# A change to a kernel

A Trainium2 kernel in raw Bass. Each change is traced through the code before it is run; then its result is given, and at the end why.

## The inputs

From the reference program:

~~~python
D_MODEL = 1024
BATCH = 1
SEQ = 256
DEPTH = 2
MLA_HEADS = 8
QK_NOPE_DIM = 64
QK_ROPE_DIM = 32
QK_HEAD_DIM = QK_NOPE_DIM + QK_ROPE_DIM
V_HEAD_DIM = 64
Q_LORA_RANK = 384
KV_LORA_RANK = 256
ROPE_THETA = 10000.0
Q_BLOCK = 128
RWKV_HEAD_DIM = 64
RWKV_HEADS = 4
RWKV_WIDTH = RWKV_HEADS * RWKV_HEAD_DIM
DECAY_LORA = 64
AAA_LORA = 64
GATE_LORA = 128
MV_LORA = 32
GN_EPS = 64e-5
CONV_WIDTH = 256
CONV_K = 3
D_FF = 4 * D_MODEL
N_BRANCH = 3
NORM_EPS = 1e-6
GATE_COLS = N_BRANCH * D_MODEL
MLA_COLS = Q_LORA_RANK + KV_LORA_RANK + QK_ROPE_DIM
RWKV_COLS = 3 * RWKV_WIDTH + DECAY_LORA + AAA_LORA + GATE_LORA
CONV_COLS = 3 * CONV_WIDTH
IN_COLS = GATE_COLS + MLA_COLS + RWKV_COLS + CONV_COLS
DEPTH_2 = 4
N_MIXERS = 4
N_CONV_LAYERS = (DEPTH_2 + 3) // 4
N_HGRN_LAYERS = (DEPTH_2 + 2) // 4
N_MLSTM_LAYERS = (DEPTH_2 + 1) // 4
N_SB_LAYERS = DEPTH_2 // 4
D_FF_2 = 2816
FFN_CONV = 3
CONV_WIDTH_2 = 31
HGRN_EXPAND = 128
HGRN_HEADS = D_MODEL // HGRN_EXPAND
def setup_inputs(seed=0):
    out = dict(first_inputs(seed))
    for name, value in second_inputs(seed + 1).items():
        if name != "x":
            out[name + "_2"] = value
    return out
def setup_inputs(seed=0):
    import zlib
    import numpy as np
    out = dict(_drawn_inputs(seed))
    spreads = {}
    factors = {'mla_q_a_norm': 8.0,
     'mla_kv_a_norm': 4.709,
     'mla_q_norm': 7.91,
     'mla_k_norm': 8.0,
     'rwkv_w2': 4.899,
     'rwkv_a0': 3.551,
     'rwkv_k_k': 3.542,
     'rwkv_k_a': 2.685,
     'rwkv_ln_w': 3.17,
     'rwkv_ln_b': 7.543,
     'rwkv_v_mu': 3.002,
     'rwkv_v0': 6.682,
     'ffn_conv_b_2': 6.168,
     'cc_b_pw1_2': 8.0,
     'cc_dw_b_2': 8.0,
     'cc_ln_g_2': 8.0,
     'cc_ln_b_2': 25.398,
     'cc_b_pw2_2': 8.0,
     'hg_lb_logits_2': 8.0,
     'hg_norm_g_2': 8.0,
     'ml_conv_b_2': 8.0,
     'ml_w_gates_2': 7.732,
     'ml_norm_g_2': 7.789,
     'ml_skip_2': 8.0}
    for name, (base, spread) in spreads.items():
        noise = np.random.default_rng([zlib.crc32(name.encode()), seed]).standard_normal(out[name].shape)
        drawn = base * np.exp(spread * noise) if base else spread * noise
        out[name] = jnp.asarray(drawn.astype(out[name].dtype))
    for name, factor in factors.items():
        out[name] = (out[name] * factor).astype(out[name].dtype)
    return out
~~~

## The kernel

This version passes the check below. Parts that the changes do not touch are left out, as marked.

~~~python
from contextlib import ExitStack, contextmanager
import numpy as np
import concourse.bass as bass
from concourse import mybir
F32 = mybir.dt.float32
I32 = mybir.dt.int32
F32R = mybir.dt.float32r
ALU = mybir.AluOpType
ACT = mybir.ActivationFunctionType
AX = mybir.AxisListType
P = 128
T = 256
NT = T // P
D = 1024
KD = D // P
L1 = 2
H_MLA, D_NOPE, D_ROPE, D_V = 8, 64, 32, 64
D_QK = D_NOPE + D_ROPE
R_Q, R_KV = 384, 256
H_RW, D_RW = 4, 64
W_RW = H_RW * D_RW
N_PAIRS = H_RW // 2
DECAY_SCALE = float(np.exp(-0.5))
R_DECAY, R_AAA, R_GATE, R_MV = 64, 64, 128, 32
D_CONV = 256
F1 = 4 * D
OFF_MLA = 3 * D
OFF_RW = OFF_MLA + R_Q + R_KV + D_ROPE
OFF_CONV = OFF_RW + 3 * W_RW + R_DECAY + R_AAA + R_GATE
GN_EPS = 64e-5
RMS_EPS = 1e-6
LN_EPS = 1e-5
ROPE_THETA = 10000.0
L2 = 4
F2 = 2816
KF = F2 // P
TAPS_CC, TAPS_FFN, TAPS_ML = 31, 3, 4
H_HG, C_HG = 8, 32
I_ML, H_ML, D_ML = 2 * D, 4, 512
K_ML = I_ML // P
H_SB, D_SB = 16, 64
ALPHA = (2.0 * L2) ** 0.25
UNIT = 2048
RING = 6
PIECE = 1024
CHUNK = 1024
CHUNKS = 4
# ... lines 48 to 53 stand in the diff
MAGIC = 12582912.0
TWO_PI = 2.0 * np.pi
PI2_HI = 6.28125
PI2_MID = float(np.float32(round((TWO_PI - PI2_HI) * 2**21) / 2**21))
PI2_LO = float(np.float32(TWO_PI - PI2_HI - PI2_MID))
PI = float(np.nextafter(np.float32(np.pi), np.float32(0)))
BIG = 3.0e38
NEG = -1.0e30
H0, OA, OB, OC, WORK = (n * KD * T for n in range(5))
H0_LOW = ARENA - KD * T
V_FIRST = H0_LOW - N_PAIRS * T
class Block:
    def __init__(self, array, lead, rows, cols, diagonal=False, pad=0, k=0):
        self.pad, self.low, self.raw, self.together = pad, 0, False, 0
        self.array, self.lead, self.rows, self.cols, self.diagonal = array, lead, rows, cols, diagonal
        self.height = rows[1] - rows[0]
        self.width = P if diagonal else pad + sum(b - a for a, b in cols)
        self.unit = self.at = 0
        self.ends_unit = False
        self.side = False
        self.tile, self.k, self.starts, self.chunk = 0, k, False, None
class SideUnit(Block):
    def __init__(self, number, quarter):
        lead, self.which = divmod(number, 6)
        super().__init__("ada_w_2", (lead,), (0, P), [(0, UNIT)])
        self.width, self.side, self.ends_unit, self.number, self.quarter = UNIT, True, True, number, quarter
        self.follows = None
    def pieces(self):
        for j in range(UNIT // PIECE):
            yield self.quarter * (UNIT // PIECE) + j, self.which * PIECE, j * PIECE
def with_sides(blocks, numbers):
    out, window = list(blocks), len(blocks) / max(1, len(numbers))
    for n, number in reversed(list(enumerate(numbers))):
        for quarter in reversed(range(4)):
            at = int(window * (n + 0.16 * quarter))
            side = SideUnit(number, quarter)
            side.follows = blocks[at]
            out.insert(out.index(blocks[at]), side)
    return out
def headwise_weights(m):
    blocks = [Block(f"ml_w_{name}_2", (0,), (m * P // 4, (m + 1) * P // 4), None, True) for name in "qkv"]
    for b in blocks:
        b.height, b.raw = P, True
    blocks[0].starts, blocks[0].together = True, 3 * P
    return blocks
def with_raw(blocks, at):
    out = []
    for b in blocks:
        if not b.side and b.k == 0 and b.tile in at:
            out.extend(at[b.tile])
        out.append(b)
    return out
def matrix(array, lead, n_rows, columns, row0=0, step=P, pad=0):
    return [Block(array, lead, (row0 + r, row0 + min(r + step, n_rows)), [c] if isinstance(c, tuple) else c, pad=pad,
                  k=r // step)
            for c in columns for r in range(0, n_rows, step)]
def by_rounds(blocks, together=1):
    tile = -1
    for b in blocks:
        tile += b.k == 0
        b.tile = tile
    first = sorted((b for b in blocks if b.tile < together), key=lambda b: (b.k, b.tile))
    first[0].starts = True
    for b in blocks:
        if b.tile >= together and b.k == 0:
            b.starts = True
    return first + [b for b in blocks if b.tile >= together]
def tiles(start, count, width=P):
    return [(start + i * width, start + (i + 1) * width) for i in range(count)]
def turned(at):
    return [(at, at + D_ROPE), (at + D_ROPE // 2, at + D_ROPE), (at, at + D_ROPE // 2)]
def weight_order():
    g = {}
    ada = iter(range(6 * L2))
    def sides(n):
        return [next(ada) for _ in range(n)]
    for l in range(L1):
        g["mla_in", l] = by_rounds(
            matrix("w_in", (l,), D, tiles(OFF_MLA, (R_Q + R_KV) // P))
            + matrix("w_in", (l,), D, [turned(OFF_MLA + R_Q + R_KV)], pad=D_NOPE), TOGETHER)
# ... lines 134 to 162 left out
    for i in range(L2):
# ... lines 164 to 174 left out
        if i == 2:
            raw = [headwise_weights(m) for m in range(K_ML)]
            g["ml_x", i] = with_raw(by_rounds(matrix("ml_w_up_2", (0,), D, tiles(0, K_ML)), TOGETHER),
                                    {t: raw[t - ML_LAG] for t in range(ML_LAG, K_ML)})
            g["ml_z", i] = with_raw(with_sides(by_rounds(matrix("ml_w_up_2", (0,), D, tiles(I_ML, K_ML))), sides(1)),
                                    {t: raw[K_ML - ML_LAG + t] for t in range(ML_LAG)})
# ... lines 181 to 210 left out
        self.index, self.order, self.unit, self.at, self.width, self.end = index, order, first.unit, first.at, 0, None
# ... lines 212 to 226 left out
                    splits.append(c)
            fresh = False
            b.chunk, c.end, c.width = c, b, b.at + b.width - c.at
    return chunks, splits
class Columns:
    def __init__(self):
        self.n, self.at, self.parts = 0, {}, []
    def add(self, name, array, index, n, rows=P):
        self.at[name] = (self.n, n)
        self.parts.append((array, index, n, rows, self.n))
        self.n += n
def parameter_columns():
    c = Columns()
    for l in range(L1):
        c.add(("attn_norm", l), "attn_norm", (l,), KD)
        c.add(("mlp_norm", l), "mlp_norm", (l,), KD)
        c.add(("q_a", l), "mla_q_a_norm", (l,), R_Q // P)
        c.add(("kv_a", l), "mla_kv_a_norm", (l,), R_KV // P)
        c.add(("q_norm", l), "mla_q_norm", (l,), 1, "turned")
        c.add(("k_norm", l), "mla_k_norm", (l,), 1, "turned")
        c.add(("mu", l), "rwkv_mu", (l,), 8)
        for name in ("w0", "a0", "k_k", "k_a", "r_k", "ln_w", "ln_b"):
            c.add((name, l), "rwkv_" + name, (l,), N_PAIRS)
        if l:
            c.add(("v_mu", l), "rwkv_v_mu", (l - 1,), 1, R_MV)
            c.add(("v0", l), "rwkv_v0", (l - 1,), N_PAIRS)
        c.add(("conv_w", l), "conv_w", (l,), 3 * D_CONV // P)
    c.add("c", "c_2", (0,), KD)
    for i in range(L2):
        c.add(("ada_b", i), "ada_b_2", (i,), 6 * KD)
        for j in range(2):
            c.add(("post_g", i, j), "post_ln_g_2", (i, j), KD)
            c.add(("post_b", i, j), "post_ln_b_2", (i, j), KD)
        c.add(("ffn_w", i), "ffn_conv_w_2", (i,), TAPS_FFN * 2 * KF)
        c.add(("ffn_b", i), "ffn_conv_b_2", (i,), 2 * KF)
    c.add("b_pw1", "cc_b_pw1_2", (0,), 2 * KD)
    c.add("dw_w", "cc_dw_w_2", (0,), TAPS_CC * KD)
    c.add("dw_b", "cc_dw_b_2", (0,), KD)
    c.add("cc_g", "cc_ln_g_2", (0,), KD)
    c.add("cc_b", "cc_ln_b_2", (0,), KD)
    c.add("b_pw2", "cc_b_pw2_2", (0,), KD)
    c.add("lb", "hg_lb_logits_2", (), L2 * KD)
    c.add("hg_norm", "hg_norm_g_2", (0,), 1)
    c.add("ml_w", "ml_conv_w_2", (0,), TAPS_ML * K_ML)
    c.add("ml_b", "ml_conv_b_2", (0,), K_ML)
    c.add("ml_norm", "ml_norm_g_2", (0,), K_ML)
    c.add("ml_skip", "ml_skip_2", (0,), K_ML)
    c.add("b_if", "ml_b_gates_2", (0,), 2, H_ML)
    c.parts.append(("ml_w_gates_2", (0,), 3 * K_ML, None, c.n))
    c.at["w_if"] = (c.n, 3 * K_ML * 2 * H_ML)
    c.n += 3 * K_ML * 2 * H_ML
    return c
N_LEVELS = 7
FIRST = P + 6
def shape_constants():
    i = np.arange(P)
    p, f = i[:, None], i[None, :]
    parts = {
        "ones": np.ones((P, P)),
        **{("eps", e): np.full((P, 1), e) for e in (RMS_EPS, LN_EPS, GN_EPS)},
        "freq": np.zeros((P, 1)),
        "quarter": np.where((p >= D_NOPE) & (p < D_QK), 0.25, 0.0),
        "right_angle": np.where((p >= D_NOPE) & (p < D_QK), np.pi / 2, 0.0),
        "ident": p == f,
        "heads": p // D_RW == f // D_RW,
        "causal_add": np.concatenate([np.zeros((P, P)), np.where(f <= p, 0.0, NEG)], 1),
        "fold": (p % D_ROPE == f % D_ROPE) & (p >= D_NOPE),
        "incl": np.concatenate([p <= f, np.ones((P, P)), p <= f], 1),
        "strict": p < f,
        "strict_add": np.concatenate([np.where(p < f, 0.0, NEG), np.zeros((P, P))], 1),
        "from_here": p >= f,
        "chunk": (p <= f) & (p // C_HG == f // C_HG),
        "sel": np.zeros((P, H_ML * P + 2 * H_ML)),
    }
    for n in range(N_LEVELS):
        w = 1 << n
        parts["level", n] = (p // (2 * w) == f // (2 * w)) & (p % (2 * w) < w) & (f % (2 * w) >= w)
    half = D_ROPE // 2
    for k in range(half):
        parts["freq"][[D_NOPE + k, D_NOPE + half + k, D_QK + half + k], 0] = np.float32(ROPE_THETA ** (-(k * 2.0 / D_ROPE)))
# ... lines 307 to 314 stand in the diff
        n += a.shape[1]
    return at, np.concatenate([np.asarray(a, np.float32) for a in parts.values()], 1)
class Chip:
    def __init__(self, nc, ctx, stream, out, groups, columns, constants, n_units):
        self.out = out
        self.nc, self.stream, self.groups, self.columns, self.constants = nc, stream, groups, columns, constants
        self.n_units = n_units
        def sb(name, n, dt=F32):
            return ctx.enter_context(nc.sbuf_tensor(name, [P, n], dt))
        self.rounded_tensors = {}
        def sb_rounded_too(name, n, cuts=()):
            t = sb(name, n)
            base = nc.sbuf_base - 4 * n
            edges = [0, *cuts, n]
            self.rounded_tensors[t.name] = n, [
                (a, z, nc.alloc_sbuf_tensor_at(f"{name}_rounded_{a}", [P, z - a], F32R, offset=base + 4 * a))
                for a, z in zip(edges, edges[1:])]
            return t
        self.ring = sb_rounded_too("ring", RING * UNIT)
        self.upper = sb_rounded_too("upper", CHUNKS * CHUNK)
        self.x = sb("x", KD * T)
        self.cols = sb("cols", columns.n)
        self.const = sb("const", sum(n for _, n in constants.values()))
        self.ada = sb("ada", L2 * 6 * KD)
        self.ada_sum = sb("ada_sum", PIECE)
        self.small = sb("small", 176)
        self.stat = sb("stat", 8 * T)
        self.cos, self.pos = sb("cos", T), sb("pos", T, I32)
        self.arena = sb_rounded_too("arena", ARENA, ARENA_CUTS)
        self.silu_c = self.small[:, 144:152]
        self.lb, self.lb_rest = self.small[:, 48:56], self.small[:, 56:64]
        self.psum = ctx.enter_context(nc.psum_tensor("psum", [P, 8 * BANK], F32))
        self.semaphores = Semaphores(nc, ctx)
        self.out_written = ctx.enter_context(nc.semaphore("out_written"))
        self.loaded = [ctx.enter_context(nc.semaphore(f"unit_loaded_{i}")) for i in range(RING)]
        self.weights = Weights(self, ctx)
    def col(self, name, k=0, n=1, rows=P):
        at, count = self.columns.at[name]
        assert k + n <= count
        return self.cols[0:rows, at + k:at + k + n]
    def con(self, name, rows=P, cols=None):
        at, n = self.constants[name]
        return self.const[0:rows, at:at + (cols or n)]
    def bank(self, i, n=BANK, rows=P, at=0):
        return self.psum[0:rows, i * BANK + at:i * BANK + at + n]
    def place(self, at, *dims, rows=P):
        n = int(np.prod(dims))
        assert at + n <= ARENA, (at, dims)
        ap = self.arena[0:rows, at:at + n]
        if len(dims) == 2:
            ap = ap.rearrange("p (a b) -> p a b", b=dims[1])
        elif len(dims) == 3:
            ap = ap.rearrange("p (a b c) -> p a b c", b=dims[1], c=dims[2])
        return ap
    def rounded(self, ap):
        pitch, parts = self.rounded_tensors[ap.tensor.name]
        row, col = divmod(ap.offset, pitch)
        a, z, tensor = next(part for part in parts if part[0] <= col < part[1])
        dims = [list(d) for d in ap.ap]
        assert dims[0][0] == pitch and col + sum(step * (n - 1) for step, n in dims[1:]) < z
        dims[0][0] = z - a
        return bass.AP(tensor=tensor, offset=row * (z - a) + col - a, ap=dims)
    def whole(self, ap):
        return self.rounded(ap).bitcast(F32)
    def split(self, upper, lower):
        return self.rounded(upper), self.rounded(lower)
    def load_unit(self, sp, u):
        slot = u % RING
        sp.dma_start(self.ring[:, slot * UNIT:(slot + 1) * UNIT], self.stream[u]).then_inc(self.loaded[slot], 16)
    def weight(self, b):
        at = (b.unit % RING) * UNIT + b.at
        return self.ring[b.low:b.low + b.height, at:at + b.width]
    def wait_loaded(self, eng, unit):
        eng.wait_ge(self.loaded[unit % RING], 16 * (unit // RING + 1))
class Weights:
    def __init__(self, chip, ctx):
        self.chip = chip
        self.chunks, self.splits = cut_chunks(chip.groups)
        signal = lambda name: ctx.enter_context(chip.nc.semaphore(name))
        self.upper_ready, self.lower_ready, self.used = signal("upper_ready"), signal("lower_ready"), signal("chunks_used")
# ... lines 395 to 412 left out
    def refill(self, sp, blocks):
        chip, per = self.chip, UNIT // PIECE
        ended = [(b.unit, self.pieces_taken, (b.number * 4 + b.quarter + 1) * per) if b.side
                 else (b.unit, self.used, b.chunk.index + 1) for b in blocks if b.ends_unit]
        for unit, signal, count in sorted(ended, key=lambda e: e[0]):
            if unit + RING < chip.n_units:
                sp.wait_ge(signal, count)
                chip.load_unit(sp, unit + RING)
    def place(self, c):
        at, to = (c.unit % RING) * UNIT + c.at, (c.order % CHUNKS) * CHUNK
        return self.chip.ring[:, at:at + c.width], self.chip.upper[:, to:to + c.width]
    def parts(self, b):
        at = (b.chunk.order % CHUNKS) * CHUNK + b.at - b.chunk.at
# ... lines 426 to 453 left out
        chip = self.chip
# ... lines 455 to 470 left out
        chip = self.chip
# ... lines 472 to 479 left out
        chip = self.chip
# ... lines 481 to 494 left out
        for at, number in sorted(self.products.items()):
# ... lines 496 to 516 left out
    with chip.nc.Block(no_gpsimd_drain=True) as st.block:
# ... lines 518 to 530 left out
    def __call__(self, ins, done=None):
# ... lines 532 to 549 left out
def project(chip, st, name, nk, epilogue, x=None, rhs=None, per=1, x_ready=None, entry=None, after=None, free=None,
# ... lines 551 to 574 left out
    def _(pe):
        for n, b in enumerate(blocks):
# ... lines 577 to 594 left out
            if split:
                upper, lower = w.parts(b)
# ... lines 597 to 647 left out
def add_and_norm(chip, st, name, nk, x, gain, h, x_ready=None, entry=None):
# ... lines 649 to 651 left out
    total, rstd = chip.stat[:, 2 * T:3 * T], chip.stat[:, 3 * T:4 * T]
# ... lines 653 to 658 left out
        pe.matmul(chip.bank(2, T), ones, total, start=True, stop=False)
# ... lines 660 to 715 left out
    project(chip, st, name, nk, epilogue, x=x, x_ready=x_ready, entry=entry, after=sums if gain else None)
# ... lines 717 to 733 left out
def first_norm(chip, st, gain, h, loaded):
# ... lines 735 to 737 left out
    squares, rstd, zeros = chip.place(OA, KD, T), chip.stat[:, 3 * T:4 * T], chip.stat[:, 0:T]
# ... lines 739 to 840 left out
        project(chip, st, name, nk, store_with_act(dst), rhs=rhs)
# ... lines 842 to 849 left out
def mla_latents(chip, st, l, x_ready, opening=None):
# ... lines 851 to 854 left out
    rstd = chip.stat[:, 2 * T:4 * T]
# ... lines 856 to 937 left out
def mla_branch(chip, l):
# ... lines 939 to 955 left out
    with fused(chip) as st:
# ... lines 957 to 1008 left out
        def _(pe):
# ... lines 1010 to 1023 left out
            for n, b in enumerate(blocks):
                if n == 0 or blocks[n - 1].chunk is not b.chunk:
                    pe.wait_ge(w.lower_ready, b.chunk.order + 1)
                weight, rest = w.parts(b)
# ... lines 1028 to 1071 left out
        stat = lambda ap, g: ap[:, of_group(g)]
# ... lines 1073 to 1109 left out
        def _(dve):
            chain = Chain(dve, dve_chain)
            for g in range(n_groups):
# ... lines 1113 to 1115 left out
                dve.tensor_reduce(stat(top, g), s0[:, of_group(g), :], AX.X, ALU.max)
                chain(dve.tensor_reduce(second(top, g), s1[:, of_group(g), :], AX.X, ALU.max))
                dve.wait_ge(factor_ready, 1)
                dve.scalar_tensor_tensor(stat(shift, g), stat(top, g), -1.0, stat(factor, g), ALU.mult, ALU.mult)
# ... lines 1120 to 1125 left out
            for g in range(n_groups):
                dve.wait_ge(exps_ready, g + 1)
                dve.reciprocal(stat(total, g), stat(total, g))
                chain(dve.reciprocal(second(total, g), second(total, g)))
                dve.tensor_tensor(s0[:, of_group(g), :], s0[:, of_group(g), :], spread(stat(total, g), P), ALU.mult)
# ... lines 1131 to 1166 left out
def rwkv_and_conv(chip, st, l):
# ... lines 1168 to 1186 left out
    regions = lambda at: chip.psum[:, at:at + 1024].rearrange("p (j t) -> p j t", t=P)
    heads = chip.con("heads")
    col = lambda name, p: chip.col((name, l), p)
# ... lines 1190 to 1261 left out
        for name, x, bank in loras:
# ... lines 1263 to 1273 left out
        for name, dst, bias, bank in [("w2", sw, "w0", 0), ("a2", a, "a0", 1)] + [("v2", share, "v0", 2)] * l:
# ... lines 1275 to 1355 left out
        pe.matmul(chip.bank(1), heads, flat(tmp), start=True, stop=True).then_inc(norms_summed, 1)
# ... lines 1357 to 1376 left out
    def conv(pe, count):
        for b in conv_todo[:count]:
# ... lines 1379 to 1381 left out
            upper, lower = w.parts(b)
# ... lines 1383 to 1387 left out
        del conv_todo[:count]
# ... lines 1389 to 1395 left out
    def _(pe):
        pe.wait_ge(gates_ready, len(loras))
        conv(pe, KD)
        for n, (left, right, need) in enumerate(((b_t, a_pad, a_ready), (k_t, a_pad, k_ready),
# ... lines 1400 to 1407 left out
            for j in range(N // 2):
                ins = pe.matmul(chip.psum[:, at + j * T:at + (j + 1) * T], by_chunk(left)[:, j, :],
# ... lines 1410 to 1424 left out
        pe.matmul(chip.bank(7), heads, flat(tmp2), start=True, stop=True).then_inc(bonus_summed, 1)
# ... lines 1426 to 1583 left out
        pe.matmul(chip.bank(1), heads, flat(y), start=True, stop=True).then_inc(mean_ready, 1)
        conv(pe, KD)
        pe.wait_ge(squared, 1)
        pe.matmul(chip.bank(2), heads, flat(y), start=True, stop=True).then_inc(var_ready, 1)
# ... lines 1588 to 1648 left out
        act.activation(flat(rstd), chip.bank(2), ACT.Ln, bias=chip.con(("eps", GN_EPS))).then_inc(root_ready, 1)
# ... lines 1650 to 1695 left out
def merge_branches(chip, st, l, branches_stored):
# ... lines 1697 to 1701 left out
    def gates(block, s, banks, steps):
        @block.scalar
        def _(act):
# ... lines 1705 to 1708 left out
            for i in range(steps):
# ... lines 1710 to 1714 left out
                psum = chip.psum[:, base:base + 3 * BANK].rearrange("p (j t) -> p j t", t=BANK)[:, :, 0:T]
                act.activation(e[i % 2], psum, ACT.Sigmoid).then_inc(s["free"], 1)
# ... lines 1717 to 1748 left out
    relu = [chip.stat[:, b * T:(b + 1) * T] for b in range(2)]
# ... lines 1750 to 1803 left out
def ada_col(chip, i, which, k, n=1):
    at = (i * 6 + which) * KD + k
# ... lines 1806 to 1808 left out
def add_and_center(chip, st, i, j, name, nk, x, x_ready=None, entry=None, bias=None):
# ... lines 1810 to 1813 left out
    scaled = [chip.stat[:, b * T:(b + 1) * T] for b in range(2)]
    total, rstd = chip.stat[:, 2 * T:3 * T], chip.stat[:, 3 * T:4 * T]
# ... lines 1816 to 1826 left out
        pe.matmul(chip.bank(1, T), ones, total, start=True, stop=False)
# ... lines 1828 to 1910 left out
    project(chip, st, name, nk, epilogue, x=x, x_ready=x_ready, entry=entry, after=statistics, free=free)
# ... lines 1912 to 1923 left out
    at = 4 * SLOT + KF * T
# ... lines 1925 to 1994 left out
def conformer(chip, i):
# ... lines 1996 to 2001 left out
    squares, rstd = slot2(chip, 3), chip.stat[:, 3 * T:4 * T]
# ... lines 2003 to 2014 left out
    with fused(chip) as st:
# ... lines 2016 to 2036 left out
        def glu(block, s, banks, steps):
# ... lines 2038 to 2074 left out
            def _(dve):
# ... lines 2076 to 2078 left out
                def take_taps(count):
                    for m, n, pair in todo[state["taps"]:state["taps"] + count]:
# ... lines 2081 to 2103 left out
        def taps(pe, start, count):
            for c in range(start, start + count):
# ... lines 2106 to 2159 left out
def hgrn_in(chip, st, i, x_ready):
# ... lines 2161 to 2209 left out
    def _(pe):
        for at, b in enumerate(blocks):
# ... lines 2212 to 2216 left out
            upper, lower = w.parts(b)
# ... lines 2218 to 2275 left out
    def outputs(block, s, banks, steps):
        @block.scalar
        def _(act):
            for c in range(steps):
# ... lines 2280 to 2282 left out
                to, src, sign = ((f, b_sum, 1.0), (ke, t1, -1.0), (qe, t1, 1.0), (t2, t2, 1.0))[c % 4]
                act.activation(to[:, part, :], src[:, part, :], ACT.Exp, scale=sign).then_inc(exps_ready, 1)
# ... lines 2285 to 2306 left out
def hgrn(chip, i):
# ... lines 2308 to 2327 left out
    both = [slice(0, H_HG), slice(H_HG, 2 * H_HG)]
    diagonal = lambda n: chip.psum[:, n * 1024:(n + 1) * 1024].rearrange("p (j t) -> p j t", t=P)
    beyond = lambda n: chip.psum[:, 2048 + n * 1024:2048 + (n + 1) * 1024].rearrange("p (j t) -> p j t", t=P)
    turned = chip.psum[:, 0:1024].rearrange("p (h t) -> p h t", t=P)
    state_ps = chip.psum[:, 1024:2048].rearrange("p (h t) -> p h t", t=P)
# ... lines 2333 to 2417 left out
            chain = Chain(dve, dve_chain)
            rates = chip.small[:, 64:128].rearrange("p (j n) -> p j n", n=per_tile)
            chain(dve.tensor_tensor(twice, rates[:, :, 1], rates[:, :, 2], ALU.mult))
            dve.tensor_tensor(later0[:, :, C_HG:2 * C_HG], part(2), wide(rate(1)), ALU.mult)
            dve.tensor_tensor(later0[:, :, 2 * C_HG:3 * C_HG], part(3), spread(twice, C_HG), ALU.mult)
            chain(dve.tensor_tensor(later1[:, :, C_HG:2 * C_HG], part(3), wide(rate(2)), ALU.mult), later_ready)
            chain(dve.tensor_copy(suffix[:, :, 2], decay[:, :, 3]))
            chain(dve.tensor_tensor(suffix[:, :, 1], decay[:, :, 2], suffix[:, :, 2], ALU.mult))
            chain(dve.tensor_tensor(suffix[:, :, 0], decay[:, :, 1], suffix[:, :, 1], ALU.mult))
            for n in range(3):
                ins = dve.tensor_tensor(k_last[:, :, n * C_HG:(n + 1) * C_HG], kd[:, :, n * C_HG:(n + 1) * C_HG],
                                        suffix[:, :, n:n + 1].broadcast_to([P, H_HG, C_HG]), ALU.mult)
            ins.then_inc(last_ready, 1)
            for n in range(2):
                dve.wait_ge(diagonal_ready, n + 1)
                dve.tensor_scalar(scores[:, both[n], :], diagonal(n), BIG, -BIG, ALU.min, ALU.max).then_inc(clamped, 1)
                dve.wait_ge(clamped, n + 1)
                dve.tensor_tensor(scores[:, both[n], :], scores[:, both[n], :], over(chip.con("chunk"), H_HG),
                                  ALU.mult).then_inc(masked, 1)
                if n == 0:
                    odd = later0.rearrange("p (h a) t -> p h a t", a=NT)[:, :, 1, :]
                    dve.wait_ge(copied, 1)
                    dve.tensor_tensor(q_inter[:, :, C_HG:P], odd, decay[:, :, 4:5].broadcast_to([P, H_HG, 3 * C_HG]),
                                      ALU.mult).then_inc(inter_ready, 1)
            for n in range(2):
                heads = slice(4 * n, 4 * n + 4)
                dve.wait_ge(state_ready, n + 1)
                dve.tensor_copy(state[:, heads, :], state_ps[:, heads, :]).then_inc(state_copied, 1)
            def gate(n):
                dve.wait_ge(normed, n + 1)
                dve.tensor_tensor(o[:, pairs[n], :], o[:, pairs[n], :], g[:, pairs[n], :], ALU.mult).then_inc(whole_ready, 1)
            def lower_of(n):
                dve.wait_ge(upper_ready, n + 1)
                dve.tensor_tensor(chip.rounded(o[:, pairs[n], :]), o[:, pairs[n], :], chip.whole(o_upper[:, pairs[n], :]),
                                  ALU.subtract)
            dve.wait_ge(gates_ready, 1)
            for n, pair in enumerate(pairs):
                dve.wait_ge(root_ready, n + 1)
                dve.scalar_tensor_tensor(flat(o[:, pair, :]), chip.bank(4 + n), chip.col("hg_norm"), flat(rstd[:, pair, :]),
                                         ALU.mult, ALU.mult).then_inc(normed, 1)
                if n:
                    gate(n - 1)
                if n > 1:
                    lower_of(n - 2)
            gate(len(pairs) - 1)
            lower_of(len(pairs) - 2)
            lower_of(len(pairs) - 1)
    def out(st):
        return ("hg_out", i), KD, chip.split(o_upper, o), None, None
    return out
def mlstm_big(chip, n):
    return chip.place(SLOT + 2 * SLOT * n, K_ML, T)
def mlstm_places(chip):
    xm, xc, q, k, z = (mlstm_big(chip, n) for n in (0, 1, 2, 3, 5))
    v = chip.place(SLOT + 2 * SLOT * 4, NT, I_ML)
    spare = SLOT
    w0, w1 = chip.place(spare, H_ML, T), chip.place(spare + H_ML * T, H_ML, P)
    s0, s1 = chip.place(spare + 1536, H_ML, T), chip.place(spare + 1536 + H_ML * T, H_ML, P)
    floor = chip.place(spare + 3072, H_ML, T)
    return xm, xc, q, k, v, z, (w0, w1, s0, s1, floor)
def mlstm_in(chip, st, i, x_ready):
    w = chip.weights
    h = chip.split(*modulated(chip))
    xm, xc, q, k, v, z, (w0, w1, s0, s1, floor) = mlstm_places(chip)
    vf = [z[:, K_ML - 5 + n, :] for n in range(2)]
    conv = [z[:, K_ML - 3 + n, :] for n in range(3)]
    row = lambda n, rows=H_ML: chip.stat[0:rows, n * T:(n + 1) * T]
    both, ig, fg, size, ln, g, ones_row, m_row = (row(n) for n in range(8))
    n_row = chip.cos[0:H_ML, :]
    v_sums = chip.small[:, 0:2 * K_ML].rearrange("p (t h c) -> p t h c", t=NT, c=D_ML // P)
    v_mean = chip.small[:, 2 * K_ML:2 * K_ML + NT * H_ML].rearrange("p (t h) -> p t h", t=NT)
    g_cols = chip.small[:, 96:96 + NT * H_ML]
    sel = chip.con("sel")
    q_bank, k_bank = chip.bank(1, T), chip.bank(1, T, at=T)
    vf_bank, v_bank = chip.bank(2, T), chip.bank(2, T, at=T)
    spread_ps = chip.psum[:, BANK:3 * BANK].rearrange("p (h t) -> p h t", t=T)
    raw = [b for name in ("ml_x", "ml_z") for b in chip.groups[name, i] if b.raw]
    made = [raw[3 * m + 2].chunk.index + 1 for m in range(K_ML)]
    xc_ready, taps_done, qk_taken, v_taken, vf_taken, gates_ready, gates_copied, rows_ready, size_ready, exp_ready, log_ready, \
        series_ready, spread_ready, exponents_ready, exps_ready, floors_spread, mean_ready, chain_done = st.signals(
# ... lines 2498 to 2509 stand in the diff
        def products(pe):
            if m:
                gate_products(pe, m - 1)
                pe.wait_ge(v_taken, m)
            pe.wait_ge(xc_ready, m + 1)
            for b in raw[3 * m:3 * m + 3]:
                chip.wait_loaded(pe, b.unit)
            wq, wk, wv = (chip.weight(b) for b in raw[3 * m:3 * m + 3])
            pe.matmul(q_bank, wq, xc[:, m, :], start=True, stop=True)
            pe.matmul(k_bank, wk, xc[:, m, :], start=True, stop=True)
            pe.matmul(vf_bank, wv, xm[:, m, :], start=True, stop=True)
            for tt in range(NT):
                ins = pe.matmul(v_bank[:, tt * P:(tt + 1) * P], xm[:, m, tt * P:(tt + 1) * P], wv, start=True, stop=True)
            ins.then_inc(w.used, 1)
        return products
    def take_qkv(act, m):
        act.wait_ge(w.used, made[m])
        act.activation(q[:, m, :], q_bank, ACT.Identity)
        act.activation(k[:, m, :], k_bank, ACT.Identity).then_inc(qk_taken, 1)
        act.activation(vf[m % 2], vf_bank, ACT.Identity).then_inc(vf_taken, 1)
        for tt in range(NT):
            ins = act.activation(v[:, tt, m * P:(m + 1) * P], v_bank[:, tt * P:(tt + 1) * P], ACT.Identity,
                                 accum_out=chip.small[:, tt * K_ML + m:tt * K_ML + m + 1])
        ins.then_inc(v_taken, 1)
    def convolve(block, s, banks, steps):
        @block.scalar
        def _(act):
            def silu(m):
                act.wait_ge(taps_done, m + 1)
                act.activation(xc[:, m, :], conv[m % 3], ACT.Silu).then_inc(xc_ready, 1)
            for m in range(steps):
                s["act_step"](act, m)
                if m >= ML_LAG:
                    take_qkv(act, m - ML_LAG)
                act.wait_ge(s["ready"], s["through"](m))
                act.activation(xm[:, m, :], banks(m)[0], ACT.Identity)
                if m >= 3:
                    act.wait_ge(xc_ready, m - 2)
                act.activation(conv[m % 3], banks(m)[0], ACT.Identity, scale=chip.col("ml_w", 3 * K_ML + m),
                               bias=chip.col("ml_b", m)).then_inc(s["free"], 1)
                if m:
                    silu(m - 1)
            silu(steps - 1)
        @block.vector
        def _(dve):
            chain = Chain(dve, s["dve_chain"])
            for m in range(steps):
                s["dve_step"](dve, m)
                dve.wait_ge(s["free"], m + 1)
                for back in (1, 2, 3):
                    tap = chip.col("ml_w", (3 - back) * K_ML + m)
                    chain(dve.scalar_tensor_tensor(conv[m % 3][:, back:T], xm[:, m, 0:T - back], tap, conv[m % 3][:, back:T],
                                                   ALU.mult, ALU.add), taps_done if back == 3 else None)
        return "act dve"
    project(chip, st, ("ml_x", i), KD, convolve, x=h, x_ready=x_ready,
            inserts={t: headwise(t - ML_LAG) for t in range(ML_LAG, K_ML)})
    def last_gates(pe):
        gate_products(pe, K_ML - 1)
    def gate_rows(pe):
# ... lines 2569 to 2576 stand in the diff
            ins = pe.matmul(spread_ps[:, hd, :], sel[0:H_ML, hd * P:(hd + 1) * P], src, start=True, stop=True)
        return ins
    def spread_maxima(pe):
        pe.wait_ge(series_ready, 1)
        for tt in range(NT):
            pe.transpose(chip.bank(0, H_ML, at=tt * H_ML), g[:, tt * P:(tt + 1) * P], chip.con("ident", H_ML, H_ML))
        spread_to_heads(pe, m_row).then_inc(spread_ready, 1)
    def spread_floors(pe):
        pe.wait_ge(exponents_ready, 1)
        spread_to_heads(pe, n_row).then_inc(floors_spread, 1)
    def gated(block, s, banks, steps):
        @block.scalar
        def _(act):
            def centre(n):
                tt, hd = divmod(n, H_ML)
                part = v[:, tt, hd * D_ML:(hd + 1) * D_ML]
                act.activation(part, part, ACT.Identity, bias=v_mean[:, tt, hd:hd + 1])
            for m in range(steps):
                s["act_step"](act, m)
                if m < ML_LAG:
                    take_qkv(act, K_ML - ML_LAG + m)
                if m >= ML_LAG + 5:
                    for c in range(3 * (m - ML_LAG - 5), min(K_ML, 3 * (m - ML_LAG - 4))):
                        act.activation(xc[:, c, :], xc[:, c, :], ACT.Identity, scale=chip.col("ml_skip", c))
                if m == ML_LAG + 3:
                    act.wait_ge(size_ready, 1)
                    act.activation(ln, size, ACT.Exp, scale=-1.0).then_inc(exp_ready, 1)
                    act.wait_ge(exp_ready, 1)
                    act.activation(ln, ln, ACT.Ln, bias=1.0).then_inc(log_ready, 1)
                if m == ML_LAG + 4:
                    act.wait_ge(mean_ready, 1)
                    centre(0)
                    centre(1)
                if m == ML_LAG + 5:
                    centre(2)
                    centre(3)
                if m == ML_LAG + 6:
                    centre(4)
                    centre(5)
                if m == ML_LAG + 8:
                    act.wait_ge(exponents_ready, 1)
                    act.activation(w0, w0, ACT.Exp)
                    act.activation(w1, w1, ACT.Exp).then_inc(exps_ready, 1)
                if m == ML_LAG + 10:
                    act.wait_ge(floors_spread, 1)
                    act.activation(floor, spread_ps, ACT.Exp, scale=-1.0)
                act.wait_ge(s["ready"], s["through"](m))
                act.activation(z[:, m, :], banks(m)[0], ACT.Identity).then_inc(s["free"], 1)
            centre(6)
            centre(7)
            w.act(act, s["last"])
        @block.vector
        def _(dve):
            chain = Chain(dve, chain_done)
            for m in range(steps):
                s["dve_step"](dve, m)
                if m == ML_LAG:
                    dve.memset(ones_row, 1.0)
                    dve.wait_ge(v_taken, K_ML)
                    chain(dve.tensor_tensor(v_mean, v_sums[:, :, :, 0], v_sums[:, :, :, 1], ALU.add))
                    for c in range(2, D_ML // P):
                        chain(dve.tensor_tensor(v_mean, v_mean, v_sums[:, :, :, c], ALU.add))
# ... lines 2639 to 2645 stand in the diff
                    chain(dve.tensor_scalar(fg, chip.bank(1, T, rows=H_ML, at=T), chip.col("b_if", 1, rows=H_ML), None,
                                            ALU.add))
                    dve.scalar_tensor_tensor(size, fg, -1.0, fg, ALU.mult, ALU.max).then_inc(size_ready, 1)
                    dve.wait_ge(size_ready, 1)
                    chain(dve.tensor_scalar(fg, fg, -1.0, 0.0, ALU.mult, ALU.max))
                if m == ML_LAG + 4:
                    dve.wait_ge(log_ready, 1)
                    chain(dve.scalar_tensor_tensor(fg, fg, -1.0, ln, ALU.mult, ALU.subtract))
                    chain(dve.tensor_tensor_scan(size, ones_row, fg, 0.0, ALU.mult, ALU.add))
                    chain(dve.tensor_tensor(g, ig, size, ALU.subtract))
                    chain(dve.tensor_tensor_scan(m_row, ones_row, g, 0.0, ALU.mult, ALU.max))
                    dve.tensor_tensor(n_row, size, m_row, ALU.add).then_inc(series_ready, 1)
                if m == ML_LAG + 7:
                    dve.wait_ge(spread_ready, 1)
                    chain(dve.tensor_copy(g_cols, chip.bank(0, NT * H_ML)))
                    for hd in range(H_ML):
                        dve.tensor_scalar(w0[:, hd, :], spread_ps[:, hd, :], -1.0, g_cols[:, hd:hd + 1], ALU.mult, ALU.add)
                        chain(dve.tensor_scalar(w1[:, hd, :], spread_ps[:, hd, P:T], -1.0,
                                                g_cols[:, H_ML + hd:H_ML + hd + 1], ALU.mult, ALU.add))
                    chain(dve.tensor_scalar(w0, w0, 0.0, None, ALU.min))
                    dve.tensor_scalar(w1, w1, 0.0, None, ALU.min).then_inc(exponents_ready, 1)
                if m == ML_LAG + 9:
                    dve.wait_ge(exps_ready, 1)
                    scale = float(D_ML) ** -0.5
                    dve.scalar_tensor_tensor(w0, w0, scale, over(chip.con("incl", cols=T), H_ML), ALU.mult, ALU.mult)
                    dve.scalar_tensor_tensor(w1, w1, scale, over(chip.con("incl", cols=P), H_ML), ALU.mult, ALU.mult)
            s["ending"](dve)
            w.dve(dve, s["last"])
        return "act dve"
    inserts = {t: headwise(K_ML - ML_LAG + t) for t in range(ML_LAG)}
    inserts.update({ML_LAG: last_gates, ML_LAG + 2: gate_rows, ML_LAG + 6: spread_maxima, ML_LAG + 9: spread_floors})
    project(chip, st, ("ml_z", i), KD, gated, x=h, inserts=inserts)
def mlstm(chip, i):
    w = chip.weights
    xm, xc, q, k, v, z, (w0, w1, s0, s1, floor) = mlstm_places(chip)
    per_head = D_ML // P
    hc, hc_upper, squares = q, mlstm_big(chip, 4), k
    rden = chip.stat[:, 0:H_ML * T].rearrange("p (h t) -> p h t", t=T)
    rstd = chip.stat[:, H_ML * T:2 * H_ML * T].rearrange("p (h t) -> p h t", t=T)
    score0 = lambda hd: chip.bank(hd % 2, T)
    score1 = lambda hd: chip.bank(hd % 2, P, at=T)
    den = chip.bank(2, T)
    var = lambda hd: chip.bank(3, T, at=hd % 2 * T)
    out_at = lambda hd: (4 + 2 * (hd % 2)) * BANK
    tiles_of = lambda hd: slice(hd * per_head, (hd + 1) * per_head)
    two = lambda u: slice(2 * u, 2 * u + 2)
    flat = lambda ap: ap.rearrange("p c t -> p (c t)")
    def out(st):
        gate_ready, scores_ready, weighted, sums_ready, sizes_ready, head_ready, head_taken, squared, var_ready, logs_ready, \
            root_ready, normed, scaled, whole_ready, upper_ready, lower_ready, chain_done = st.signals(
                "gate_ready", "scores_ready", "weighted", "sums_ready", "sizes_ready", "head_ready", "head_taken", "squared",
                "var_ready", "logs_ready", "root_ready", "normed", "scaled", "whole_ready", "x_upper_ready", "x_lower_ready",
                "head_chain")
        first_chunk = next(b for b in chip.groups["ml_down", i] if not b.side).chunk.index
        @st.block.tensor
        def _(pe):
            ones = chip.con("ones")
            def scores(hd):
                if hd >= 2:
                    pe.wait_ge(weighted, hd - 1)
                for c in range(per_head):
                    m = hd * per_head + c
                    pe.matmul(score0(hd), k[:, m, 0:P], q[:, m, :], start=(c == 0), stop=(c == per_head - 1))
                for c in range(per_head):
                    m = hd * per_head + c
                    ins = pe.matmul(score1(hd), k[:, m, P:T], q[:, m, P:T], start=(c == 0), stop=(c == per_head - 1))
                ins.then_inc(scores_ready, 1)
            def values(hd):
                pe.wait_ge(weighted, hd + 1)
                if hd:
                    pe.wait_ge(sizes_ready, hd)
                pe.matmul(den, ones, s0[:, hd, :], start=True, stop=False, skip_group_check=True)
                pe.matmul(den[:, P:T], ones, s1[:, hd, :], start=False, stop=True,
                          skip_group_check=True).then_inc(sums_ready, 1)
                if hd >= 2:
                    pe.wait_ge(head_taken, hd - 1)
                for c in range(per_head):
                    m = hd * per_head + c
                    to = chip.psum[:, out_at(hd) + c * T:out_at(hd) + (c + 1) * T]
                    pe.matmul(to, v[:, 0, m * P:(m + 1) * P], s0[:, hd, :], start=True, stop=False,
# ... lines 2726 to 2750 left out
        def _(act):
            for hd in range(H_ML):
                act.activation(z[:, tiles_of(hd), :], z[:, tiles_of(hd), :], ACT.Silu).then_inc(gate_ready, 1)
            for pair in range(H_ML // 2):
# ... lines 2755 to 2763 left out
            for u in range(K_ML // 2):
                act.wait_ge(whole_ready, u + 1)
                act.activation(chip.rounded(hc_upper[:, two(u), :]), hc[:, two(u), :], ACT.Identity).then_inc(upper_ready, 1)
                if u >= K_ML // 4:
                    w.act(act, first_chunk + u - K_ML // 4)
        @st.block.vector
        def _(dve):
# ... lines 2771 to 2775 left out
            def divide(hd):
# ... lines 2777 to 2781 left out
                ps = chip.psum[:, out_at(hd):out_at(hd) + per_head * T].rearrange("p (c t) -> p c t", t=T)
# ... lines 2783 to 2799 left out
            def lower_of(u):
# ... lines 2801 to 2803 left out
                if u >= K_ML // 4:
                    w.dve(dve, first_chunk + u - K_ML // 4)
# ... lines 2806 to 2813 left out
            dve.wait_ge(head_taken, H_ML)
            n = K_ML // 2
# ... lines 2816 to 2824 left out
        return ("ml_down", i), K_ML, chip.split(hc_upper, hc), lower_ready, None
# ... lines 2826 to 2845 left out
def stick_breaking(chip, i):
# ... lines 2847 to 2858 left out
    scores_of = lambda g: chip.psum[:, (g % 2) * (n0 + n1):][:, 0:n0 + n1]
# ... lines 2860 to 2864 left out
    two = lambda u: slice(2 * u, 2 * u + 2)
    def out(st):
# ... lines 2867 to 2875 left out
        def _(pe):
# ... lines 2877 to 2908 left out
            def values(n, ks):
                if n and ks[0] == 0:
                    pe.wait_ge(v_taken, NT)
                for k in ks:
# ... lines 2913 to 2916 left out
                    upper, lower = w.parts(b)
# ... lines 2918 to 3046 left out
        chip = Chip(nc, ctx, stream, out, groups, columns, constants, n_units)
# ... lines 3048 to 3051 left out
def features_first(a, rows=P):
    return a.reshape(-1, rows).T
def kernel(**inputs):
# ... lines 3055 to 3075 left out
    columns = parameter_columns()
    cols = np.zeros((P, columns.n), np.float32)
    for array, index, n, rows, at in columns.parts:
# ... lines 3079 to 3100 left out
~~~

## The check

Each version is built for the chip and then run in the instruction-level simulator with its race detector on. The run must end, and the outputs must be finite and agree with the reference within bounds. A version can fail by a data race, a semaphore race, a deadlock, NaN or inf, wrong values, a read of memory that it has not written, or a refusal by the build. The simulator fills memory that was never written with NaN and refuses most reads of bytes that still belong to an earlier tile.

## Change 1, to the kernel above

~~~diff
--- before.py
+++ after.py
@@ -48,6 +48,7 @@
 TOGETHER = 4
 RAW = ("w2", "a2", "v2", "g2")
 ML_LAG = 5
+GATE_ROWS = 32
 ARENA = 28672
 ARENA_CUTS = (8192, 16384, 26624)
 BANK = 512
@@ -307,8 +308,9 @@
         parts["freq"][D_QK + k, 0] = -parts["freq"][D_NOPE + k, 0]
     for h in range(H_ML):
         parts["sel"][h, h * P:(h + 1) * P] = 1.0
-        parts["sel"][h, H_ML * P + h] = 1.0
-        parts["sel"][H_ML + h, H_ML * P + H_ML + h] = 1.0
+        for n in range(3):
+            parts["sel"][GATE_ROWS * n + h, H_ML * P + h] = 1.0
+            parts["sel"][GATE_ROWS * n + H_ML + h, H_ML * P + H_ML + h] = 1.0
     at, n = {}, 0
     for name, a in parts.items():
         at[name] = (n, a.shape[1])
@@ -2498,12 +2500,14 @@
             "xc_ready", "taps_done", "qk_taken", "v_taken", "vf_taken", "gates_ready", "gates_copied", "rows_ready",
             "size_ready", "exp_ready", "log_ready", "series_ready", "spread_ready", "exponents_ready", "exps_ready",
             "floors_spread", "mean_ready", "gates_chain")
+    def gate_part(n, ap, count=T):
+        return ap[GATE_ROWS * n:GATE_ROWS * n + 2 * H_ML, 0:count]
     def gate_products(pe, m):
         pe.wait_ge(qk_taken, m + 1)
         pe.wait_ge(vf_taken, m + 1)
         for n, src in enumerate((q[:, m, :], k[:, m, :], vf[m % 2])):
-            ins = pe.matmul(chip.bank(0, T, rows=2 * H_ML), chip.col("w_if", 8 * (n * K_ML + m), 8), src,
-                            start=(m == 0 and n == 0), stop=(m == K_ML - 1 and n == 2))
+            ins = pe.matmul(gate_part(n, chip.psum), chip.col("w_if", 8 * (n * K_ML + m), 8), src,
+                            start=(m == 0), stop=(m == K_ML - 1))
         if m == K_ML - 1:
             ins.then_inc(gates_ready, 1)
     def headwise(m):
@@ -2569,8 +2573,9 @@
         pe.wait_ge(gates_copied, 1)
         for j in range(2):
             at = H_ML * P + j * H_ML
-            ins = pe.matmul(chip.bank(1, T, rows=H_ML, at=j * T), sel[0:2 * H_ML, at:at + H_ML], row(0, 2 * H_ML),
-                            start=True, stop=True)
+            for n in range(3):
+                ins = pe.matmul(chip.bank(1, T, rows=H_ML, at=j * T), gate_part(n, sel[:, at:at + H_ML], H_ML),
+                                gate_part(n, chip.stat), start=(n == 0), stop=(n == 2))
         ins.then_inc(rows_ready, 1)
     def spread_to_heads(pe, src):
         for hd in range(H_ML):
@@ -2639,7 +2644,9 @@
                     dve.tensor_scalar(v_mean, v_mean, -1.0 / D_ML, None, ALU.mult).then_inc(mean_ready, 1)
                 if m == ML_LAG + 1:
                     dve.wait_ge(gates_ready, 1)
-                    dve.tensor_copy(row(0, 2 * H_ML), chip.bank(0, T, rows=2 * H_ML)).then_inc(gates_copied, 1)
+                    for n in range(3):
+                        ins = dve.tensor_copy(gate_part(n, chip.stat), gate_part(n, chip.psum))
+                    ins.then_inc(gates_copied, 1)
                 if m == ML_LAG + 3:
                     dve.wait_ge(rows_ready, 1)
                     dve.tensor_scalar(ig, chip.bank(1, T, rows=H_ML), chip.col("b_if", 0, rows=H_ML), None, ALU.add)
~~~

### Trace

1. The hunks, in order.
 - `GATE_ROWS = 32` is a new constant.
 - `sel` now holds selector ones at rows 0, 32 and 64 (plus h, and plus 4+h) in columns 512 to 519.
 - `gate_part(n, ap, count)` names partitions 32n to 32n+7.
 - `gate_products` used one accumulation over 16·3 matmuls in PSUM bank 0, rows 0:8. It now uses three accumulations at rows 0:8, 32:40 and 64:72, columns 0:256.
 - `gate_rows` used one K=8 matmul per j. It now uses three K=8 matmuls per j, from partitions 0, 32 and 64, into bank 1, rows 0:4.
 - The Vector copy becomes three copies from PSUM bank 0 to `stat`, with one increment of `gates_copied`.

2. Constants. `sel` has shape [128, 4·128+8] = [128, 520]. For n=2, h=3 the rows are 67 and 71 and the columns 515 and 519, all inside. The slice for j=0 is 512:516. Row 32n+h has its one at column h, and rows 32n+4+h are zero there. For j=1 the slice is 516:520, where rows 32n+4+h have the ones and rows 32n+h have zeros. The ones at `h * P` stay below column 512. Each j therefore picks the input gates (0..3) or the forget gates (4..7) from each part, and three parts added give the old sum. `spread_to_heads` still reads `sel[0:H_ML, hd * P:...]`, whose contents are unchanged. Arithmetic closes.

3. Gate products, first trip. For m=0 the sources are q, k and vf[0], with n=0, 1, 2. `start=(m == 0)` is true for all three. Would the second start erase the first group's bits? The Trainium skill's PSUM page gives the zero region of a first matmul as the bank times the 32-partition quadrants written. M=8 at partition 0 touches quadrant 0 only, at 32 quadrant 1, at 64 quadrant 2. Each start clears only its own quadrant. The same page calls groups in different quadrants of one bank independent.

4. Middle and last trips. At m=7 no start is set and each matmul adds onto its own quadrant. At m=15 each has `stop=True`, and `ins` is the n=2 matmul, which raises `gates_ready` to 1. Matmuls finish in program order on the tensor engine, so the increment covers n=0 and n=1. The weights slice `8 * (n * K_ML + m)` peaks at 8·47+8 = 384 = 3·16·8 columns, which equals `w_if`. Output starts of 0, 32 and 64 are legal column-tile starts, and different column tiles may write one bank at once on disjoint partitions.

5. Does anything else write bank 0 in quadrants 1 and 2 during the accumulation? `q_bank`, `k_bank`, `vf_bank` and `v_bank` are banks 1 and 2. The banks given by `banks(m)` and the adaptive side products stand in omitted lines, so nothing is claimed of them. A 128-row writer there would also have covered old rows 0:8.

6. Copy. At m=6 (`ML_LAG + 1`) Vector waits for `gates_ready` ≥ 1 and copies three [8,256] blocks, PSUM partition 32n to SBUF partition 32n. Both ends are fp32 and start on a quadrant boundary. Each copy has one input, so the hang form with two SBUF inputs is absent. Is one increment on the last copy enough? The Vector queue is strict FIFO. The three blocks are disjoint, so no read-after-write lies between them. The tensor engine's consumer waits on the last copy's completion. Closes.

7. Are the new `stat` rows written before they are read? `gate_part(n, chip.stat)` reads `stat[32n:32n+8, 0:256]`, exactly the copy's destinations. The row views `ig`, `fg` and the rest begin at column 256, and `both` is column block 0. No later printed line overwrites rows 32 or 64 there before `gate_rows` at tile 7. Nothing unwritten is read.

8. `gate_rows`, run by hand. After `gates_copied` ≥ 1, for j=0:
 - n=0: operands start at partition 0, K=8, `start=True`, output bank 1 rows 0:4, columns 0:256.
 - n=1: operands start at partition 32, K=8, `start=False`, same output.
 - n=2: operands start at partition 64, K=8, `stop=True`, same output.
 For j=1 the same three go to columns 256:512 of the same bank. The flags are right: n=0 of j=1 clears the bits of bank 1, quadrant 0, but j=0 has already been issued complete and its data stays. `rows_ready` rises once, on the sixth matmul.

9. Which array tiles do these use? The Trainium skill's TensorE page takes the row tile from where the stationary and moving operands start in SBUF. K=8 at 0, 32 and 64 gives three different row tiles, and M=4 at partition 0 gives one shared column tile. Such matmuls run concurrently, with starts about 4 ns apart, while 256 columns stream for far longer. All three then write bank 1, quadrant 0, at the same addresses.

10. Is that order safe? The PSUM page states that different row tiles may not access the same bank at the same time, and that software must synchronise them. It measured two TensorE writes from different row tiles into one bank × quadrant as a `PSUM_COLLISION` at four or more fp32 columns; here there are 256. Between n=0, n=1 and n=2 there is no wait or semaphore at all. Only the tensor queue's issue order stands between them. Completion in program order does not help, because the streams overlap before either finishes. The old code had a single matmul from row tile 0 for each j, so this conflict is new. Neither is the pair n=2 of j=0 and n=0 of j=1 separated: different columns, same bank and quadrant.

11. Remaining places. Vector reads bank 1 rows 0:4 after `rows_ready` ≥ 1, so that cross-engine pair is ordered. The earlier q and k outputs in bank 1 use full 128-row contraction and are not tiled. `series_ready`, `spread_ready` and later counts are unchanged, and no wait was left without its increment, so no deadlock appears. No new value can become NaN.

12. Weighing. Selector values, zero regions, copies and counts all close. The one fault found is the accumulation in `gate_rows` of three row tiles into one bank × quadrant with nothing ordering them. It breaks a stated hardware rule on every schedule. What stays open is whether the simulator's detector models row-tile overlap or treats the tensor queue as serial; in the serial case the values would be right and the version would pass. The forecast is a PSUM bank conflict reported at the `gate_rows` matmuls, with moderate confidence.

Verdict before the run: it fails with a data race (chance of passing: 47 in 100).

### Result

The version failed with a data race.

~~~text
PsumBankConflict: PSUM bank conflict (core 0): PE WRITE(psum) and the earlier PE WRITE(psum) both use PSUM bank 1, partitions 0-31, and nothing orders them: the earlier instruction is PE instruction #12676 and engine PE is only synchronized with PE instructions through #12651. PSUM collision: two Tensor Engine matmuls from different row tiles (stationary operands at SBUF partitions 0 and 32, tiling mode 32x32) write the same PSUM bank quadrant (partitions 0-3 and 0-3) without ordering. The PE array runs different row tiles of one tiling mode concurrently; on trn2 this is NRT error 1004 (PSUM_COLLISION) at 4 or more fp32 columns per matmul and silently wrong sums at 1-2 columns.
Prior Instruction I-24662 :  PE Matmult wait:S[stage_35]>=1 out=[dt.float32@psum_set+512:[[4096, 4], [1, 256]]] in=[dt.float32@stat_set:[[2048, 8], [1, 256]], dt.float32@const_set+2310:[[3214, 8], [1, 4]]] start_tensor_calc=True stop_tensor_calc=False tile_size=(32, 32) tile_position=(0, 0) 
Current Instruction I-24663 :  PE Matmult out=[dt.float32@psum_set+512:[[4096, 4], [1, 256]]] in=[dt.float32@stat_set+65536:[[2048, 8], [1, 256]], dt.float32@const_set+105158:[[3214, 8], [1, 4]]] start_tensor_calc=False stop_tensor_calc=False tile_size=(32, 32) tile_position=(32, 0) 
~~~

## Trying a fix

Step 10 found it: #12676 (stationary at partition 0) and the next matmul (partition 32) write bank 1, partitions 0-3, unordered. A repair needs one row tile: one matmul over partitions 0-71 per `j`. The gaps' zero selectors need finite data, so `stat` is zeroed first.

~~~diff
--- before.py
+++ after.py
@@ -2503,4 +2503,5 @@
     def gate_part(n, ap, count=T):
         return ap[GATE_ROWS * n:GATE_ROWS * n + 2 * H_ML, 0:count]
+    gate_span = 2 * GATE_ROWS + 2 * H_ML
     def gate_products(pe, m):
         pe.wait_ge(qk_taken, m + 1)
@@ -2574,7 +2575,6 @@
         for j in range(2):
             at = H_ML * P + j * H_ML
-            for n in range(3):
-                ins = pe.matmul(chip.bank(1, T, rows=H_ML, at=j * T), gate_part(n, sel[:, at:at + H_ML], H_ML),
-                                gate_part(n, chip.stat), start=(n == 0), stop=(n == 2))
+            ins = pe.matmul(chip.bank(1, T, rows=H_ML, at=j * T), sel[0:gate_span, at:at + H_ML], row(0, gate_span),
+                            start=True, stop=True)
         ins.then_inc(rows_ready, 1)
     def spread_to_heads(pe, src):
@@ -2645,4 +2645,5 @@
                 if m == ML_LAG + 1:
                     dve.wait_ge(gates_ready, 1)
+                    chain(dve.memset(row(0, gate_span), 0.0))
                     for n in range(3):
                         ins = dve.tensor_copy(gate_part(n, chip.stat), gate_part(n, chip.psum))
~~~

Each `j` now has one matmul, both starting at partition 0 with the same height, so no two row tiles meet in bank 1. The selector rows between the parts are zero, and `chain` orders the memset before the copies. The memset also touches rows 8-31 and 40-63 of `stat`; an earlier user of those rows in left-out lines is the main risk, a small one because the copies into neighbouring rows raised no complaint. Chance of passing: 90 in 100.

The patched version passed the check.

The pass confirms that one matmul per `j` over partitions 0-71 cures the fault; this version was not run on a chip. The three products in bank 0 stay. The three parts are now summed inside the contraction of that one matmul, at the price of a memset and a wait before the copies. One row tile is not the only repair, as "needs" above suggests: a wait between the matmuls of different row tiles, or a bank for each row tile, would also meet the rule. Neither was tried. No run without the memset shows that it is needed. That `chain` orders it rests on `Chain`, whose lines are left out.

## Why change 1 failed

The deciding rule stands in both the message and the Trainium skill's PSUM page: matmuls from different row tiles of one tiling mode must not write one bank and quadrant at the same time, and software must order them. Before the change, one matmul per `j` read `row(0, 2 * H_ML)` from partition 0, so every write of `gate_rows` came from row tile 0. A chip would be harmed: that page measured error 1004 at four or more fp32 columns.

The trace in hindsight. The forecast was right. Steps 9 and 10 decided it, and both hold. Step 5 left `banks(m)` and the side products open, since their lines are left out. Step 12's doubt, whether the detector models row-tile overlap, is settled: it does. The reported pair is the first that step 10 lists; the check stopped there, so the later pairs, n=1 with n=2 and n=2 of j=0 with n=0 of j=1, were not reported. In the patched version no such pair is left in `gate_rows`: each `j` has one matmul, and both start at partition 0 with the same height. It keeps the three quadrant accumulations in bank 0 and passes, in line with step 3, though this settles nothing about a chip.

To carry over. When small-K matmuls, of one accumulation or of several, have SBUF operands that start in different row tiles of one tiling mode, check whether they write one PSUM bank and quadrant with no wait or explicit drain between them; correct `start` and `stop` flags, disjoint columns and issue order do not make that safe.
